# A change to a kernel

A Trainium2 kernel in raw Bass. Each change is traced through the code before it is run; then its result is given, and at the end why.

## The inputs

From the reference program:

~~~python
D_MODEL = 1024
BATCH = 1
SEQ = 256
DEPTH = 2
DEC_BATCH = 8
DEC_SEQ = 8
PAST_LEN = 2048
PAGE_SIZE = 128
PLE_DIM = 256
W_POOL = 512
POOL_WINDOWS = (2, 4, 8, 16)
N_POOL_GROUPS = 4
POOL_GROUP = W_POOL // N_POOL_GROUPS
POOL_BUF = max(POOL_WINDOWS) - 1
W_SCONV = 512
SCONV_K = 3
W_CCONV = 512
CCONV_K = 31
D_FF = 2816
N_BRANCH = 3
IN_COLS = W_POOL + 3 * W_SCONV + 2 * W_CCONV + N_BRANCH * D_MODEL
EPS = 1e-6
kernel_name = "hybrid_pool_shortconv_conformer_decoder_step"
~~~

The reference program's inputs, by name, type and shape:

~~~text
x_prompt: float32 [1, 256, 1024]
x_sample: float32 [8, 8, 1024]
p_prompt: float32 [2, 1, 256, 256]
p_sample: float32 [2, 8, 8, 256]
state_pool: float32 [2, 8, 15, 512]
state_sconv: float32 [2, 8, 2, 512]
state_cconv: float32 [2, 8, 30, 512]
g_f1_pre: float32 [2, 1024]
w_f1_gate: float32 [2, 1024, 2816]
w_f1_up: float32 [2, 1024, 2816]
w_f1_down: float32 [2, 2816, 1024]
g_f1_post: float32 [2, 1024]
g_mix_pre: float32 [2, 1024]
w_in: float32 [2, 1024, 6144]
pool_w: float32 [2, 4, 128, 128]
pool_scale: float32 [2, 512]
w_pool_out: float32 [2, 512, 1024]
sc_conv: float32 [2, 3, 512]
w_sc_out: float32 [2, 512, 1024]
cf_conv: float32 [2, 31, 512]
cf_conv_b: float32 [2, 512]
cf_ln_g: float32 [2, 512]
cf_ln_b: float32 [2, 512]
w_cf_out: float32 [2, 512, 1024]
w_o: float32 [2, 1024, 1024]
g_mix_post: float32 [2, 1024]
g_f2_pre: float32 [2, 1024]
w_f2_gate: float32 [2, 1024, 2816]
w_f2_up: float32 [2, 1024, 2816]
w_f2_down: float32 [2, 2816, 1024]
g_f2_post: float32 [2, 1024]
g_ple_pre: float32 [2, 1024]
w_ple_gate: float32 [2, 1024, 1024]
w_ple_proj: float32 [2, 256, 1024]
g_ple_post: float32 [2, 1024]
g_final: float32 [1024]
~~~

## The kernel

This version passes the check below. Parts that the changes do not touch are left out, as marked.

~~~python
from contextlib import ExitStack
import concourse.bass as bass
from concourse import mybir
F32 = mybir.dt.float32
F32R = mybir.dt.float32r
ALU = mybir.AluOpType
ACT = mybir.ActivationFunctionType
P = 128
DEPTH = 2
D = 1024
DFF = 2816
W = 512
PLE = 256
SEQ, NSEQ, SLEN = 256, 8, 8
T = SEQ + NSEQ * SLEN
TPAD = 384
DT, FT, WT, PT = D // P, DFF // P, W // P, PLE // P
EPS = 1e-6
CK, SK, WMAX = 31, 3, 16
CH, SH, AH = CK - 1, SK - 1, WMAX - 1
def padded(h):
    return h + SEQ + NSEQ * (h + SLEN)
PHASES = [("f1_up", FT // 2, DT), ("f1_dn", DT // 2, FT // 2),
# ... lines 24 to 28 left out
PAIRS = {n: p for n, p, _ in PHASES}
# ... lines 30 to 39 left out
_SQ = [("post1", DT), ("pre1", DT), ("ln", WT), ("post2", DT), ("pre2", DT),
       ("post3", DT), ("pre3", DT), ("post4", DT), ("pre4", DT)]
SQ0 = {n: sum(k for _, k in _SQ[:i]) for i, (n, _) in enumerate(_SQ)}
NSQ = sum(k for _, k in _SQ)
STAT = {n: i for i, (n, _) in enumerate(_SQ)}
NSTAT = len(_SQ)
X0 = {"b1": 0, "m": DT, "b2": 2 * DT, "b3": 3 * DT, "b4": 4 * DT}
NX = 5 * DT
# ... lines 48 to 56 left out
_COLS = [("g_f1_post", DT), ("g_mix_pre", DT), ("g_mix_post", DT), ("g_f2_pre", DT), ("g_f2_post", DT),
         ("g_ple_pre", DT), ("g_ple_post", DT), ("g_next", DT), ("pool_scale", WT), ("cf_conv_b", WT),
         ("cf_ln_g", WT), ("cf_ln_b", WT), ("sc_conv", SK * WT), ("cf_conv", CK * WT)]
COL = {n: sum(k for _, k in _COLS[:i]) for i, (n, _) in enumerate(_COLS)}
NCOL = sum(k for _, k in _COLS)
# ... lines 62 to 66 left out
def trunk(nc, x, par, side, early, streams, y, states):
    with ExitStack() as ctx:
        def sb(name, cols, dt=F32, where=ctx):
            return where.enter_context(nc.sbuf_tensor(name, [P, *cols], dt))
        def sem(name):
            return ctx.enter_context(nc.semaphore(name))
# ... lines 73 to 81 left out
        sg = sb("sg", [RING3, T])
        sq = sb("sq", [2, T])
# ... lines 84 to 86 left out
        cur = sb("cur", [NCOL])
# ... lines 88 to 99 left out
        with ExitStack() as ffn:
            mid_hi = sb("mid_hi", [FT, T], F32R, ffn)
            mid_lo = sb("mid_lo", [FT, T], F32R, ffn)
# ... lines 103 to 106 left out
        cc = sb("cc", [WT, T])
        y0_hi = sb("y0_hi", [WT, T], F32R)
        y0_lo = sb("y0_lo", [WT, T], F32R)
        y1_hi = sb("y1_hi", [WT, T], F32R)
        y1_lo = sb("y1_lo", [WT, T], F32R)
        gate = sb("gate", [DT, T])
        win = sb("win", [2, padded(AH)])
        pmf = sb("pmf", [T])
        ps = ctx.enter_context(nc.psum_tensor("ps", [P, 8, 512], F32))
        STATB = 7
# ... lines 117 to 122 stand in the diff
        const_ready = sem("const_ready")
        w_hi = sem("w_hi")
        w_lo = sem("w_lo")
# ... lines 126 to 131 stand in the diff
        rinv_ready = sem("rinv_ready")
        bc_full = sem("bc_full")
        rb_ready = sem("rb_ready")
        par_ready = sem("par_ready")
        step_t = sem("step_t")
        h_ready = sem("h_ready")
        xhi_ready = sem("xhi_ready")
        x_ready = sem("x_ready")
        sig = sem("sig")
        swi = sem("swi")
        mid_ready = sem("mid_ready")
# ... lines 143 to 151 left out
        pw_hi_ready = sem("pw_hi_ready")
        poolw_done = sem("poolw_done")
# ... lines 154 to 167 stand in the diff
        y_ready = sem("y_ready")
        tick = sem("tick")
        block = ctx.enter_context(nc.Block())
        def v_half(L, ph, pair, j):
            return L * NHALF + 4 * (PAIR0[ph] + pair) + j + 1
# ... lines 173 to 181 stand in the diff
            return L * NSIG + SIG0[name] + m + 1
        def prompt(t):
# ... lines 184 to 190 left out
        def part(i, buf, hist_rows, tile, at):
            row = buf[:, tile, :]
            return pad_sample(row, hist_rows, at) if i else pad_prompt(row, hist_rows, at)
        def tok(i, row):
            return sample(row) if i else prompt(row)
# ... lines 196 to 210 stand in the diff
                sp.wait_ge(pw_split, L * 2 + 2)
                sp.dma_start(hist[:, 0:PT * T + WT * P], early[bass.ds(L, 1), :, :].rearrange("a p n -> (a p) n")).then_inc(early_in, 16)
                for ph, n, _ in PHASES:
                    if ph == "f1_dn":
                        sp.wait_ge(pw_split, L * 2 + 4)
# ... lines 216 to 226 stand in the diff
                whi, wlo = w_hi_sb[:, w, n:n + P], w_lo_sb[:, w, n:n + P]
                pe.matmul(out, whi, rhs_hi, start=start, stop=False, skip_group_check=True)
                pe.matmul(out, whi, rhs_lo, start=False, stop=False, skip_group_check=True)
# ... lines 230 to 251 stand in the diff
                        products(ps[:, FIRST_BANKS[j], 0:T], j, k * P, x_hi[:, k, :], x_lo[:, k, :], k == 0, False)
                for j in range(4):
                    for k in range(half, DT):
                        if j == 0:
# ... lines 256 to 295 stand in the diff
                    for c in range(2):
                        q = 2 * j + c
                        pe.wait_ge(moved, v_moved(L, ph, q) - 4)
                        for k in range(kt):
                            mm = products(ps[:, q % 4, 0:T], j, k * 2 * P + c * P, rhs_hi[:, k, :], rhs_lo[:, k, :],
# ... lines 301 to 317 stand in the diff
                pe.wait_ge(yb_ready, L * WT + WT)
                narrow(L, "out0", WT, y0_hi, y0_lo)
                pair_of_x(L, "gate1", 0, v_moved(L, "gate1", 0))
# ... lines 321 to 364 stand in the diff
                if j % 2 == 0:
                    act.wait_ge(raw_in[j // 2], (L * NPAIR + PAIR0[ph] + pair + 1) * 16)
                act.wait_ge(halves_done, v_half(L, ph, pair, j))
# ... lines 368 to 389 stand in the diff
                    act.activation(x_hi[:, m, :], h[:, m, :], ACT.Copy,
                                   scale=cur[:, COL[gain] + m:COL[gain] + m + 1]).then_inc(xhi_ready, 1)
                    square(h[:, m, :], L, name, m, m % 2)
# ... lines 393 to 401 stand in the diff
            def up_step(L, ph, nxt, pair, prev_pair):
                for j in range(4):
                    split(L, nxt, pair, j)
                    if j % 2 == 1:
# ... lines 406 to 415 stand in the diff
                up_step(L, up, dn, 0, PAIRS[up] - 1)
# ... lines 417 to 434 left out
            def gates(L, ph, group, name, m0, nxt, pair):
                for j in range(4):
                    split(L, nxt, pair, j)
# ... lines 438 to 458 stand in the diff
                act.wait_ge(par_ready, L + 1)
                ffn(L, "f1_up", "f1_dn", "glu", "post1", "g_f1_post")
                boundary(L, 0, "post1", "pre1", "g_mix_pre")
                for pair in range(2):
                    nxt = [("glu", 1), ("short", 0)][pair]
# ... lines 464 to 480 left out
                for j in range(4):
                    split(L, "gate1", 1, j)
                    sigmoid(gate[:, j, :], ga[:, j % 2, :], L, "gate1", j)
# ... lines 484 to 490 stand in the diff
                    sigmoid(gate[:, 4 + j, :], ga[:, j % 2, :], L, "gate1b", j)
                for j in range(4):
# ... lines 493 to 527 stand in the diff
                ffn(L, "f2_up", "f2_dn", "pg", "post3", "g_f2_post")
                boundary(L, 2, "post3", "pre3", "g_ple_pre")
                gates(L, "pg", "pg", "pg", 0, "pg", 1)
                for j in range(4):
                    split(L, "pp", 0, j)
                    sigmoid(gate[:, 4 + j, :], ga[:, j % 2, :], L, "pg", 4 + j)
# ... lines 534 to 541 stand in the diff
        @block.vector
        def _(dve):
            def split(L, ph, pair, j):
                dve.wait_ge(w_hi, v_half(L, ph, pair, j))
                n = HALF[ph]
# ... lines 547 to 565 stand in the diff
                            dve.wait_ge(h_ready, L * 4 * DT + n * DT + i - 1)
                        dve.tensor_tensor(ga[:, i % 2, :], f[:, i, :], bc, ALU.mult).then_inc(step_t, 1)
                    if i >= 2:
                        m = i - 2
                        dve.wait_ge(xhi_ready, v_x(L, b, m))
# ... lines 571 to 578 stand in the diff
                for j in range(4):
                    split(L, nxt, pair, j)
                    g = j // 2
                    dve.wait_ge(halves_done, v_half(L, ph, prev_pair, j) + 4)
                    if j % 2 == 0:
                        dve.wait_ge(mid_ready, L * 2 * FT + which * FT + 2 * prev_pair + g + 1)
# ... lines 585 to 593 stand in the diff
                    up_step(L, up, which, up, i, i - 1, range(4))
# ... lines 595 to 599 left out
            def gate_step(L, ph, group, pair, nxt, sname, m0, banks=range(4), taps=(), short=False):
                for j in range(4):
                    split(L, *nxt, j)
                    dve.wait_ge(halves_done, v_half(L, ph, pair, j) + 4)
                    dve.wait_ge(sig, v_sig(L, sname, m0 + j - 2))
                    move(ga[:, j % 2, :], banks[j])
                    if short:
                        short_gate(L, j)
                    if j < len(taps):
                        long_taps(L, taps[j])
# ... lines 610 to 625 left out
            def short_conv(L, t):
                dve.wait_ge(cv_ready, L * WT + t + 1)
                for k in range(SK):
                    c = COL["sc_conv"] + k * WT + t
                    for i in range(2):
                        src, dst = part(i, sbuf, SH, t, k), tok(i, f[:, t, :])
                        if k == 0:
                            dve.tensor_scalar(dst, src, cur[:, c:c + 1], None, ALU.mult).then_inc(c3, 1)
                        else:
                            dve.wait_ge(c3, L * NC3 + 2 * SK * t + 2 * (k - 1) + i + 1)
                            dve.scalar_tensor_tensor(dst, src, cur[:, c:c + 1], dst, ALU.mult, ALU.add).then_inc(c3, 1)
            def short_gate(L, t):
                dve.wait_ge(c3, L * NC3 + 2 * SK * (t + 1))
                dve.wait_ge(moved, v_moved(L, "bgate", t))
                dve.tensor_tensor(f[:, t, :], f[:, t, :], bg[:, t, :], ALU.mult).then_inc(c3, 1)
            dve.memset(ssq[:, T:TPAD], 0.0).then_inc(w_lo, 4)
            dve.memset(ones[:, :], 1.0).then_inc(moved, 4)
# ... lines 643 to 660 stand in the diff
                dve.wait_ge(par_ready, L + 1)
                ffn(L, "f1_up", "f1_dn", "glu", 0, "post1")
                boundary(L, 0, "b1", "post1", "pre1", "g_mix_pre")
                for n, (ph, pair, nxt) in enumerate([("glu", 0, ("glu", 1)), ("glu", 1, ("short", 0)),
                                                     ("short", 0, ("short", 1)), ("short", 1, ("pool", 0))]):
                    for j in range(4):
                        split(L, *nxt, j)
                        dve.wait_ge(halves_done, v_half(L, ph, pair, j) + 4)
# ... lines 669 to 689 left out
                for j in range(4):
                    split(L, "gate1", 0, j)
                    dve.wait_ge(halves_done, v_half(L, "out0", 0, j) + 4)
                    for m in (2 * j, 2 * j + 1):
# ... lines 694 to 708 stand in the diff
                            n = (b - 1) * DT + m
                            if n >= 2:
                                dve.wait_ge(added, L * 2 * DT + n - 1)
                            dve.tensor_tensor(gb[:, m % 2, :], ps[:, m % 4, 0:T], gate[:, m, :], ALU.mult).then_inc(moved, 1)
# ... lines 713 to 718 stand in the diff
                add_branch(1, ("gate2", 0), False)
                dve.wait_ge(ln_mean, L + 1)
# ... lines 721 to 752 stand in the diff
                gate_step(L, "pg", "pg", 0, ("pg", 1), "pg", 0, banks=FIRST_BANKS)
                gate_step(L, "pg", "pg", 1, ("pp", 0), "pg", 4)
                for m in range(DT):
                    if m % 2 == 0:
                        dve.wait_ge(halves_done, v_half(L, "pp", 0, m // 2) + 4)
                    dve.wait_ge(sig, v_sig(L, "pg", m))
# ... lines 759 to 767 stand in the diff
        @block.gpsimd
        def _(pool):
            def wait_alone(s, value):
                pool.wait_ge(s, value)
                pool.sem_inc(tick, 1)
# ... lines 773 to 802 left out
            def pooling(L, g):
# ... lines 804 to 829 left out
                pool.tensor_copy(y1_hi[:, g, :], pmf[:, :]).then_inc(pstep, 1)
                s += 1
                pool.wait_ge(pstep, n + s)
                pool.tensor_tensor(y1_lo[:, g, :], pmf[:, :], y1_hi[:, g, :].bitcast(F32), ALU.subtract).then_inc(pm_ready, 1)
                pool.wait_ge(pm_ready, L * WT + g + 1)
            pool.memset(ident[:, :], 0.0).then_inc(const_ready, 1)
# ... lines 836 to 841 stand in the diff
                               pattern=[[-1, P]], channel_multiplier=1).then_inc(const_ready, 1)
            pool.wait_ge(const_ready, 5)
            pool.memset(gb[:, 0, :], 0.0).then_inc(const_ready, 1)
            with pool.Fori(0, DEPTH) as L:
# ... lines 846 to 896 left out
                def add_branch(b):
                    for m in range(DT):
# ... lines 899 to 901 left out
                        pool.tensor_tensor(f[:, m, :], f[:, m, :], gb[:, m % 2, :], ALU.add).then_inc(added, 1)
                for t in range(1, WT):
# ... lines 904 to 906 left out
                    else:
# ... lines 908 to 922 stand in the diff
                    hidden(L, "f2_up", 1, i)
# ... lines 924 to 933 left out
def _layout(i):
# ... lines 935 to 937 left out
    for n in ("1", "2"):
        g = _tiles(i[f"w_f{n}_gate"], DT, FT).swapaxes(1, 2)
# ... lines 940 to 945 stand in the diff
    pairs = lambda a, b: np.stack([a, b], 2).reshape(DEPTH, 2 * WT, DT, P, P)
    gate = lambda n: z[:, 6 * WT + n * DT:6 * WT + (n + 1) * DT]
# ... lines 948 to 954 left out
    st["wo"] = _slots(_tiles(i["w_o"], DT, DT).swapaxes(1, 2))
    st["pg"] = _slots(_tiles(i["w_ple_gate"], DT, DT).swapaxes(1, 2))
# ... lines 957 to 960 left out
    nxt = np.concatenate([i["g_f1_pre"][1:], i["g_final"][None]])
    blocks = []
    for l in range(DEPTH):
        src = dict({n: i[n][l] for n, _ in _COLS if n != "g_next"}, g_next=nxt[l])
# ... lines 965 to 971 left out
    par = np.concatenate(blocks, 1)
# ... lines 973 to 1010 left out
~~~

## The check

Each version is built for the chip and then run in the instruction-level simulator with its race detector on. The run must end, and the outputs must be finite and agree with the reference within bounds. A version can fail by a data race, a semaphore race, a deadlock, NaN or inf, wrong values, a read of memory that it has not written, or a refusal by the build. The simulator fills memory that was never written with NaN and refuses most reads of bytes that still belong to an earlier tile.

## Change 1, to the kernel above

~~~diff
--- before.py
+++ after.py
@@ -117,6 +117,7 @@
         bc = ps[:, STATB, 64:64 + T]
         FIRST_BANKS = (4, 5, 6, 3)
         loaded = sem("loaded")
+        loaded_rest = sem("loaded_rest")
         raw_in = [sem("raw_in0"), sem("raw_in1")]
         early_in = sem("early_in")
         side_in = sem("side_in")
@@ -126,6 +127,7 @@
         halves_done = sem("halves_done")
         moved = sem("moved")
         squared = sem("squared")
+        f_out = sem("f_out")
         summed = sem("summed")
         stat_full = sem("stat_full")
         root_ready = sem("root_ready")
@@ -154,14 +156,17 @@
         ya_hi = sem("ya_hi")
         yb_ready = sem("yb_ready")
         yb_step = sem("yb_step")
-        yc_ready = sem("yc_ready")
+        silu_even = sem("silu_even")
+        silu_odd = sem("silu_odd")
+        yc_hi = sem("yc_hi")
+        yc_even = sem("yc_even")
+        yc_odd = sem("yc_odd")
         added = sem("added")
         ln_sum = sem("ln_sum")
         ln_mean = sem("ln_mean")
         ln_step = sem("ln_step")
         ln_sig = sem("ln_sig")
         ln_y = sem("ln_y")
-        yc_step = sem("yc_step")
         hist_in = sem("hist_in")
         staged = sem("staged")
         stored = sem("stored")
@@ -173,9 +178,11 @@
         def v_moved(L, ph, n):
             return L * NMOVED + MOVED0[ph] + n + 5
         def v_sq(L, name, m):
-            return DT + L * NSQ + SQ0[name] + m + 1
+            return L * NSQ + (m + 1 if name is None else DT + SQ0[name] + m + 1)
+        def v_f(L, n, m):
+            return (L * 4 + n) * DT + m + 3
         def v_stat(L, name):
-            return L * NSTAT + STAT[name] + 2
+            return L * NSTAT + (1 if name is None else STAT[name] + 2)
         def v_x(L, b, m):
             return DT + L * NX + X0[b] + m + 1
         def v_sig(L, name, m):
@@ -196,15 +203,18 @@
         @block.sync
         def _(sp):
             sp.dma_start(pars[:, :], par).then_inc(loaded, 16)
-            sp.dma_start(h[:, :, :], x.rearrange("p (k t) -> p k t", t=T)).then_inc(loaded, 16)
-            def load_pair(L, ph, pair):
+            for c in range(2):
+                k = slice(c * (DT // 2), (c + 1) * (DT // 2))
+                sp.dma_start(h[:, k, :], x.rearrange("p (k t) -> p k t", t=T)[:, k, :]).then_inc((loaded, loaded_rest)[c], 16)
+            def load_pair(L, ph, pair, layer=None):
                 src = streams[ph]
                 for s in range(2):
                     sp.wait_ge(w_lo, L * NHALF + 4 * (PAIR0[ph] + pair) + 2 * s + 2)
-                    row = (L * PAIRS[ph] + pair) * 2 + s
+                    row = ((L if layer is None else layer) * PAIRS[ph] + pair) * 2 + s
                     sp.dma_start(raw[:, 2 * s:2 * s + 2, 0:HALF[ph]],
                                  src[bass.ds(row, 1), :, :].rearrange("a p (h n) -> (a p) h n", h=2)
                                  ).then_inc(raw_in[s], 16)
+            load_pair(0, "f1_up", 0)
             with sp.Fori(0, DEPTH) as L:
                 sp.wait_ge(stored, L * 16 + 16)
                 sp.sem_inc(tick, 1)
@@ -216,11 +226,12 @@
                         sp.dma_start(hist[:, 0:sum(HISTORY)],
                                      side[bass.ds(L, 1), :, :].rearrange("a p n -> (a p) n")).then_inc(side_in, 16)
                     if n > 2:
-                        with sp.Fori(0, n) as i:
+                        with sp.Fori(1 if ph == "f1_up" else 0, n) as i:
                             load_pair(L, ph, i)
                     else:
                         for i in range(n):
                             load_pair(L, ph, i)
+                load_pair(L + 1, "f1_up", 0, layer=DEPTH - 1)
         @block.tensor
         def _(pe):
             def products(out, w, n, rhs_hi, rhs_lo, start, stop):
@@ -230,22 +241,26 @@
                 return pe.matmul(out, wlo, rhs_hi, start=False, stop=stop, skip_group_check=True)
             def wait_half(L, ph, pair, j):
                 pe.wait_ge(w_lo, v_half(L, ph, pair, j) + 4)
-            def pair_of_x(L, ph, pair, moved0, between={}, stat=None):
+            def pair_of_x(L, ph, pair, moved0, between={}, stat=None, banks_free=False, last=None, xl=None):
                 for j in range(4):
                     wait_half(L, ph, pair, j)
-                    if moved0 is not None:
+                    if j < 3 and banks_free:
+                        pass
+                    elif j == 3 and last is not None:
+                        pe.wait_ge(moved, last)
+                    else:
                         pe.wait_ge(moved, moved0 + j - 4)
                     for k in range(DT):
+                        if xl is not None and j == 0:
+                            pe.wait_ge(x_ready, xl + k + 1)
                         mm = products(ps[:, j, 0:T], j, k * P, x_hi[:, k, :], x_lo[:, k, :], k == 0, k == DT - 1)
                     mm.then_inc(halves_done, 1)
                     if j in between:
                         between[j](L, stat)
-            def first_pair(L, ph, xname, xl, moved0, stat=None):
+            def first_pair(L, ph, xl, stat):
                 half = DT // 2
                 for j in range(4):
                     wait_half(L, ph, 0, j)
-                if moved0 is not None:
-                    pe.wait_ge(moved, moved0 - 1)
                 for k in range(half):
                     pe.wait_ge(x_ready, xl + k + 1)
                     for j in range(4):
@@ -256,40 +271,36 @@
                             pe.wait_ge(x_ready, xl + k + 1)
                         mm = products(ps[:, FIRST_BANKS[j], 0:T], j, k * P, x_hi[:, k, :], x_lo[:, k, :], False, k == DT - 1)
                     mm.then_inc(halves_done, 1)
-                    if j == 1 and stat is not None:
-                        sums(*stat)
-                    if j == 2 and stat is not None:
-                        spread(*stat)
+                    if j == 1:
+                        sums(L, stat)
+                    if j == 2:
+                        spread(L, stat)
             def sums(L, name):
-                if name is None:
-                    pe.wait_ge(summed, DT)
-                    v = 1
-                else:
-                    n = WT if name == "ln" else DT
-                    pe.wait_ge(summed, v_sq(L, name, n - 1))
+                n = WT if name == "ln" else DT
+                pe.wait_ge(summed, v_sq(L, name, n - 1))
                 for t in range(3):
                     mm = pe.matmul(ps[:, STATB, t:t + 1], ssq[:, t * P:(t + 1) * P], ones[:, 0:1], start=True, stop=True)
                 mm.then_inc(stat_full, 1)
             def spread(L, name):
-                pe.wait_ge(rinv_ready, 1 if name is None else v_stat(L, name))
+                pe.wait_ge(rinv_ready, v_stat(L, name))
                 for t in range(3):
                     n = min(P, T - t * P)
                     mm = pe.matmul(ps[:, STATB, 64 + t * P:64 + t * P + n], rinv[:, t:t + 1].broadcast_to([P, P]),
                                    ident[:, 0:n], start=True, stop=True)
                 mm.then_inc(bc_full, 1)
-            def down(L, ph, which, moved_all, sq):
+            def down(L, ph, up, which, n):
                 with pe.Fori(0, PAIRS[ph]) as i:
-                    pe.wait_ge(moved, moved_all)
-                    for g in range(2):
-                        pe.wait_ge(squared, v_sq(L, sq, 2 * i + g - 2))
-                        for c in range(2):
-                            j = 2 * g + c
-                            wait_half(L, ph, i, j)
-                            pe.wait_ge(mid_ready, L * 2 * FT + which * FT + 2 + (c + 1) * (FT // 2))
-                            for k in range(FT // 2):
-                                m = c * (FT // 2) + k
-                                mm = products(ps[:, g, 0:T], j, k * P, mid_hi[:, m, :], mid_lo[:, m, :], m == 0, m == FT - 1)
-                            mm.then_inc(halves_done, 1)
+                    pe.wait_ge(moved, v_moved(L, up, 4 * PAIRS[up] - 3))
+                    for j in range(4):
+                        g, c = j % 2, j // 2
+                        wait_half(L, ph, i, j)
+                        if c == 0:
+                            pe.wait_ge(f_out, v_f(L, n, 2 * i + g - 2))
+                        pe.wait_ge(mid_ready, L * 2 * FT + which * FT + 2 + (c + 1) * (FT // 2))
+                        for k in range(FT // 2):
+                            m = c * (FT // 2) + k
+                            mm = products(ps[:, g, 0:T], j, k * P, mid_hi[:, m, :], mid_lo[:, m, :], m == 0, m == FT - 1)
+                        mm.then_inc(halves_done, 1)
             def narrow(L, ph, kt, rhs_hi, rhs_lo):
                 for j in range(4):
                     wait_half(L, ph, 0, j)
@@ -301,17 +312,16 @@
                                           k == 0, k == kt - 1)
                     mm.then_inc(halves_done, 1)
             pe.wait_ge(const_ready, 6)
-            sums(0, None)
-            spread(0, None)
             with pe.Fori(0, DEPTH) as L:
-                first_pair(L, "f1_up", "b4", L * NX, v_moved(L, "f1_up", 0))
-                with pe.Fori(1, PAIRS["f1_up"]) as i:
+                first_pair(L, "f1_up", L * NX, None)
+                pair_of_x(L, "f1_up", 1, v_moved(L, "f1_up", 4), banks_free=True)
+                with pe.Fori(2, PAIRS["f1_up"]) as i:
                     pair_of_x(L, "f1_up", i, v_moved(L, "f1_up", 4 * i))
-                down(L, "f1_dn", 0, v_moved(L, "f1_up", 4 * PAIRS["f1_up"] - 1), "post1")
+                down(L, "f1_dn", "f1_up", 0, 0)
                 sums(L, "post1")
                 spread(L, "post1")
-                first_pair(L, "glu", "b1", v_x(L, "b1", -1), None, (L, "pre1"))
-                pair_of_x(L, "glu", 1, v_moved(L, "glu", 4))
+                first_pair(L, "glu", v_x(L, "b1", -1), "pre1")
+                pair_of_x(L, "glu", 1, v_moved(L, "glu", 4), banks_free=True)
                 for ph in ("short", "pool", "bgate", "gate0"):
                     for i in range(PAIRS[ph]):
                         pair_of_x(L, ph, i, v_moved(L, ph, 4 * i))
@@ -321,44 +331,47 @@
                 pe.wait_ge(pw_split, L * 2 + 4)
                 for g in range(WT):
                     pe.wait_ge(pm_ready, L * WT + g + 1)
-                    pe.wait_ge(moved, v_moved(L, "poolw", g) - 4)
+                    if g == 3:
+                        pe.wait_ge(moved, v_moved(L, "gate1", 3))
+                    out = ps[:, FIRST_BANKS[g], 0:T]
                     whi, wlo = pw_hi[:, g * P:(g + 1) * P], pw_lo[:, g * P:(g + 1) * P]
-                    pe.matmul(ps[:, g, 0:T], whi, y1_hi[:, g, :], start=True, stop=False)
-                    pe.matmul(ps[:, g, 0:T], whi, y1_lo[:, g, :], start=False, stop=False)
-                    pe.matmul(ps[:, g, 0:T], wlo, y1_hi[:, g, :], start=False, stop=True).then_inc(poolw_done, 1)
-                pair_of_x(L, "gate1", 1, v_moved(L, "gate1b", 0))
+                    pe.matmul(out, whi, y1_hi[:, g, :], start=True, stop=False)
+                    pe.matmul(out, whi, y1_lo[:, g, :], start=False, stop=False)
+                    pe.matmul(out, wlo, y1_hi[:, g, :], start=False, stop=True).then_inc(poolw_done, 1)
+                pair_of_x(L, "gate1", 1, v_moved(L, "gate1", 4), last=v_moved(L, "poolw", 3))
                 pe.wait_ge(moved, v_moved(L, "poolw", WT - 1))
                 narrow(L, "out1", WT, y0_hi, y0_lo)
                 pe.wait_ge(ln_sum, L * (WT - 1) + WT - 1)
                 pe.matmul(bc, meanw[:, :], pmf[:, :], start=True, stop=True).then_inc(ln_mean, 1)
-                pair_of_x(L, "gate2", 0, v_moved(L, "gate2", 0))
-                pair_of_x(L, "gate2", 1, v_moved(L, "gate2", 4), {0: sums, 1: spread}, "ln")
-                pe.wait_ge(yc_ready, L * WT + WT)
+                pair_of_x(L, "gate2", 0, v_moved(L, "gate2", 0), {2: sums, 3: spread}, "ln")
+                pair_of_x(L, "gate2", 1, v_moved(L, "gate2", 4))
+                pe.wait_ge(yc_even, L * 2 + 2)
+                pe.wait_ge(yc_odd, L * 2 + 2)
                 narrow(L, "out2", WT, y1_hi, y1_lo)
-                first_pair(L, "wo", "m", v_x(L, "m", -1), v_moved(L, "out2", 8))
+                pair_of_x(L, "wo", 0, v_moved(L, "out2", 8), xl=v_x(L, "m", -1))
                 for j in range(4):
                     wait_half(L, "wo", 1, j)
-                    if j == 3:
-                        pe.wait_ge(squared, v_sq(L, "post2", 3))
+                    pe.wait_ge(f_out, v_f(L, 1, j))
                     for k in range(DT):
                         mm = products(ps[:, j, 0:T], j, k * P, x_hi[:, k, :], x_lo[:, k, :], k == 0, k == DT - 1)
                     mm.then_inc(halves_done, 1)
                 sums(L, "post2")
                 spread(L, "post2")
-                first_pair(L, "f2_up", "b2", v_x(L, "b2", -1), None, (L, "pre2"))
-                with pe.Fori(1, PAIRS["f2_up"]) as i:
+                first_pair(L, "f2_up", v_x(L, "b2", -1), "pre2")
+                pair_of_x(L, "f2_up", 1, v_moved(L, "f2_up", 4), banks_free=True)
+                with pe.Fori(2, PAIRS["f2_up"]) as i:
                     pair_of_x(L, "f2_up", i, v_moved(L, "f2_up", 4 * i))
-                down(L, "f2_dn", 1, v_moved(L, "f2_up", 4 * PAIRS["f2_up"] - 1), "post3")
+                down(L, "f2_dn", "f2_up", 1, 2)
                 sums(L, "post3")
                 spread(L, "post3")
-                first_pair(L, "pg", "b3", v_x(L, "b3", -1), None, (L, "pre3"))
-                pair_of_x(L, "pg", 1, v_moved(L, "pg", 4))
+                first_pair(L, "pg", v_x(L, "b3", -1), "pre3")
+                pair_of_x(L, "pg", 1, v_moved(L, "pg", 4), banks_free=True)
                 narrow(L, "pp", PT, p_hi[:, :].rearrange("p (k t) -> p k t", t=T),
                        p_lo[:, :].rearrange("p (k t) -> p k t", t=T))
                 sums(L, "post4")
                 spread(L, "post4")
-                sums(L, "pre4")
-                spread(L, "pre4")
+            sums(DEPTH, None)
+            spread(DEPTH, None)
         @block.scalar
         def _(act):
             def split(L, ph, pair, j):
@@ -368,22 +381,22 @@
                 n = HALF[ph]
                 act.activation(w_hi_sb[:, j, 0:n], raw[:, j, 0:n], ACT.Copy).then_inc(w_hi, 1)
             def square(src, L, name, m, par):
-                act.wait_ge(summed, v_sq(L, name, m - 2) if name else m - 1)
+                act.wait_ge(summed, v_sq(L, name, m - 2))
                 act.activation(sq[:, par, :], src, ACT.Square).then_inc(squared, 1)
             def finish_root(L, name):
-                act.wait_ge(stat_full, 1 if name is None else v_stat(L, name))
+                act.wait_ge(stat_full, v_stat(L, name))
                 twice = 4.0 if name in ("post1", "post3") else 1.0
                 width = W if name == "ln" else D
                 e = eps[:, 1:2] if twice == 4.0 else eps[:, 0:1]
                 act.activation(root[:, :], ps[:, STATB, 0:3], ACT.Sqrt, bias=e, scale=twice / width).then_inc(root_ready, 1)
             def keep_rb(L, name):
-                act.wait_ge(bc_full, 1 if name is None else v_stat(L, name))
+                act.wait_ge(bc_full, v_stat(L, name))
                 act.activation(rb[:, :], bc, ACT.Copy).then_inc(rb_ready, 1)
-            def out_of_psum(src, L, name, m, par, gain):
+            def output(src, L, name, m, par, gain):
+                square(src, L, name, m, par)
                 act.activation(f[:, bass.ds(m, 1), :] if not isinstance(m, int) else f[:, m, :], src, ACT.Copy,
                                scale=cur[:, bass.ds(COL[gain] + m, 1)] if not isinstance(m, int)
-                               else cur[:, COL[gain] + m:COL[gain] + m + 1])
-                square(src, L, name, m, par)
+                               else cur[:, COL[gain] + m:COL[gain] + m + 1]).then_inc(f_out, 1)
             def chase(L, b, gain, name, n):
                 for m in range(DT):
                     act.wait_ge(h_ready, L * 4 * DT + n * DT + m + 1)
@@ -393,9 +406,10 @@
             def boundary(L, n, post, pre, gain):
                 finish_root(L, post)
                 chase(L, None, gain, pre, n)
-                finish_root(L, pre)
-                act.preload_act_table(ACT.Sigmoid)
-                keep_rb(L, pre)
+                if n < 3:
+                    finish_root(L, pre)
+                    act.preload_act_table(ACT.Sigmoid)
+                    keep_rb(L, pre)
             def sigmoid(out, src, L, ph, n):
                 act.wait_ge(moved, v_moved(L, ph, n))
                 act.activation(out, src, ACT.Sigmoid).then_inc(sig, 1)
@@ -406,10 +420,10 @@
                         sigmoid(sg[:, j // 2, :], ga[:, j // 2, :], L, ph, 4 * prev_pair + j - 1)
             def down_step(L, ph, nxt, pair, prev_pair, name, gain):
                 for j in range(4):
+                    if j >= 2:
+                        act.wait_ge(halves_done, v_half(L, ph, prev_pair, j) + 4)
+                        output(ps[:, j % 2, 0:T], L, name, 2 * prev_pair + j % 2, j % 2, gain)
                     split(L, nxt, pair, j)
-                    if j % 2 == 1:
-                        act.wait_ge(halves_done, v_half(L, ph, prev_pair, j) + 4)
-                        out_of_psum(ps[:, j // 2, 0:T], L, name, 2 * prev_pair + j // 2, j // 2, gain)
             def ffn(L, up, dn, after, name, gain):
                 with act.Fori(1, PAIRS[up]) as i:
                     up_step(L, up, up, i, i - 1)
@@ -438,21 +452,24 @@
                     sigmoid(gate[:, m0 + j, :], ga[:, j % 2, :], L, group, j)
                     if ph != "pg":
                         product3(L)
-            act.wait_ge(loaded, 32)
             act.wait_ge(const_ready, 6)
             act.preload_act_table(ACT.Sqrt)
             for m in range(DT):
+                if m == 0:
+                    act.wait_ge(loaded, 32)
+                if m == DT // 2:
+                    act.wait_ge(loaded_rest, 16)
                 act.activation(x_hi[:, m, :], h[:, m, :], ACT.Copy,
                                scale=pars[:, FIRST_G + m:FIRST_G + m + 1]).then_inc(xhi_ready, 1)
                 if m >= 2:
                     act.wait_ge(summed, m - 1)
                 act.activation(sq[:, m % 2, :], h[:, m, :], ACT.Square).then_inc(squared, 1)
-            finish_root(0, None)
-            keep_rb(0, None)
-            act.preload_act_table(ACT.Sigmoid)
+            for j in range(4):
+                split(0, "f1_up", 0, j)
             with act.Fori(0, DEPTH) as L:
-                for j in range(4):
-                    split(L, "f1_up", 0, j)
+                finish_root(L, None)
+                act.preload_act_table(ACT.Sigmoid)
+                keep_rb(L, None)
                 act.wait_ge(early_in, L * 16 + 16)
                 act.activation(p_hi[:, :], p_raw, ACT.Copy).then_inc(pw_hi_ready, 1)
                 act.activation(pw_hi[:, :], pw_raw, ACT.Copy).then_inc(pw_hi_ready, 1)
@@ -484,7 +501,7 @@
                     product3(L)
                 for g in range(WT):
                     act.wait_ge(poolw_done, L * WT + g + 1)
-                    act.activation(y0_hi[:, g, :], ps[:, g, 0:T], ACT.Copy,
+                    act.activation(y0_hi[:, g, :], ps[:, FIRST_BANKS[g], 0:T], ACT.Copy,
                                    scale=cur[:, COL["pool_scale"] + g:COL["pool_scale"] + g + 1]).then_inc(ya_hi, 1)
                 for j in range(4):
                     split(L, "out1", 0, j)
@@ -493,35 +510,39 @@
                     split(L, "gate2", 0, j)
                 for j in range(4):
                     split(L, "gate2", 1, j)
-                    act.wait_ge(ln_step, L * 3 * WT + j + 1)
-                    square(cc[:, j, :], L, "ln", j, j % 2)
+                    if j < 2:
+                        for t in (2 * j, 2 * j + 1):
+                            act.wait_ge(ln_step, L * 3 * WT + t + 1)
+                            square(cc[:, t, :], L, "ln", t, t % 2)
                     sigmoid(gate[:, j, :], ga[:, j % 2, :], L, "gate2", j)
-                act.preload_act_table(ACT.Sqrt)
-                finish_root(L, "ln")
-                act.preload_act_table(ACT.Sigmoid)
+                    if j == 2:
+                        act.preload_act_table(ACT.Sqrt)
+                        finish_root(L, "ln")
+                        act.preload_act_table(ACT.Sigmoid)
+                for t in range(WT):
+                    act.wait_ge(ln_step, L * 3 * WT + WT + t + 1)
+                    act.activation(sg[:, t, :], cc[:, t, :], ACT.Sigmoid,
+                                   scale=cur[:, COL["cf_ln_g"] + t:COL["cf_ln_g"] + t + 1],
+                                   bias=cur[:, COL["cf_ln_b"] + t:COL["cf_ln_b"] + t + 1]).then_inc(ln_sig, 1)
                 for j in range(4):
                     split(L, "out2", 0, j)
-                    act.wait_ge(ln_step, L * 3 * WT + WT + j + 1)
-                    if j >= 2:
-                        act.wait_ge(yc_ready, L * WT + j - 1)
-                    act.activation(sg[:, j % 2, :], cc[:, j, :], ACT.Sigmoid,
-                                   scale=cur[:, COL["cf_ln_g"] + j:COL["cf_ln_g"] + j + 1],
-                                   bias=cur[:, COL["cf_ln_b"] + j:COL["cf_ln_b"] + j + 1]).then_inc(ln_sig, 1)
                     sigmoid(gate[:, 4 + j, :], ga[:, j % 2, :], L, "gate2", 4 + j)
-                for j in range(4):
-                    split(L, "wo", 0, j)
+                    if j < 2:
+                        for t in (j, j + 2):
+                            act.wait_ge((silu_even, silu_odd)[j], L * 2 + t // 2 + 1)
+                            act.activation(y1_hi[:, t, :], cc[:, t, :], ACT.Copy).then_inc(yc_hi, 1)
+                for j in range(4):
                     for m in (2 * j, 2 * j + 1):
+                        if m % 2:
+                            split(L, "wo", 0, j)
                         act.wait_ge(added, L * 2 * DT + DT + m + 1)
                         act.activation(x_hi[:, m, :], f[:, m, :], ACT.Copy).then_inc(xhi_ready, 1)
                 act.preload_act_table(ACT.Sqrt)
-                for j in range(4):
-                    split(L, "wo", 1, j)
-                    act.wait_ge(halves_done, v_half(L, "wo", 0, j) + 4)
-                    out_of_psum(ps[:, FIRST_BANKS[j], 0:T], L, "post2", j, j % 2, "g_mix_post")
-                for j in range(4):
-                    split(L, "f2_up", 0, j)
-                    act.wait_ge(halves_done, v_half(L, "wo", 1, j) + 4)
-                    out_of_psum(ps[:, j, 0:T], L, "post2", 4 + j, j % 2, "g_mix_post")
+                for pair, nxt in ((0, ("wo", 1)), (1, ("f2_up", 0))):
+                    for j in range(4):
+                        act.wait_ge(halves_done, v_half(L, "wo", pair, j) + 4)
+                        output(ps[:, j, 0:T], L, "post2", 4 * pair + j, j % 2, "g_mix_post")
+                        split(L, *nxt, j)
                 boundary(L, 1, "post2", "pre2", "g_f2_pre")
                 act.wait_ge(staged, L * 6 + 6)
                 act.dma_start(states[bass.ds(L, 1), :, :].rearrange("a p n -> (a p) n"), hist[:, :]).then_inc(stored, 16)
@@ -534,8 +555,12 @@
                 act.preload_act_table(ACT.Sqrt)
                 for m in range(DT):
                     act.wait_ge(moved, v_moved(L, "pp", m))
-                    out_of_psum(gate[:, m, :], L, "post4", m, m % 2, "g_ple_post")
+                    output(gate[:, m, :], L, "post4", m, m % 2, "g_ple_post")
+                    if m % 2:
+                        split(L + 1, "f1_up", 0, m // 2)
                 boundary(L, 3, "post4", "pre4", "g_next")
+            finish_root(DEPTH, None)
+            keep_rb(DEPTH, None)
             act.wait_ge(y_ready, DT)
             act.dma_start(y, f[:, :, :].rearrange("p k t -> p (k t)")).then_inc(stored, 16)
             act.wait_ge(stored, 16 * DEPTH + 32)
@@ -547,19 +572,20 @@
                 dve.tensor_tensor(w_lo_sb[:, j, 0:n], raw[:, j, 0:n], w_hi_sb[:, j, 0:n].bitcast(F32),
                                   ALU.subtract).then_inc(w_lo, 1)
             def add_square(L, name, m, par):
-                dve.wait_ge(squared, v_sq(L, name, m) if name else m + 1)
+                dve.wait_ge(squared, v_sq(L, name, m))
                 first = isinstance(m, int) and m == 0
                 if first:
                     dve.tensor_copy(ssq[:, 0:T], sq[:, par, :]).then_inc(summed, 1)
                 else:
-                    dve.wait_ge(summed, v_sq(L, name, m - 1) if name else m)
+                    dve.wait_ge(summed, v_sq(L, name, m - 1))
                     dve.tensor_tensor(ssq[:, 0:T], ssq[:, 0:T], sq[:, par, :], ALU.add).then_inc(summed, 1)
             def invert(L, name):
-                dve.wait_ge(root_ready, 1 if name is None else v_stat(L, name))
+                dve.wait_ge(root_ready, v_stat(L, name))
                 dve.reciprocal(rinv[:, :], root[:, :]).then_inc(rinv_ready, 1)
             def boundary(L, n, b, post, pre, gain):
                 invert(L, post)
                 dve.wait_ge(bc_full, v_stat(L, post))
+                dve.wait_ge(f_out, v_f(L, n, DT - 1))
                 for i in range(DT + 2):
                     if i < DT:
                         if i >= 2:
@@ -571,8 +597,9 @@
                         dve.scalar_tensor_tensor(x_lo[:, m, :], h[:, m, :], cur[:, COL[gain] + m:COL[gain] + m + 1],
                                                  x_hi[:, m, :].bitcast(F32), ALU.mult, ALU.subtract).then_inc(x_ready, 1)
                         add_square(L, pre, m, m % 2)
-                invert(L, pre)
-                dve.wait_ge(rb_ready, L * 4 + n + 2)
+                if n < 3:
+                    invert(L, pre)
+                    dve.wait_ge(rb_ready, L * 4 + n + 2)
             def move(out, bank):
                 dve.tensor_tensor(out, ps[:, bank, 0:T], rb[:, :], ALU.mult).then_inc(moved, 1)
             def up_step(L, ph, which, nxt, pair, prev_pair, banks):
@@ -585,9 +612,9 @@
                     move((ga, gb)[j % 2][:, g, :], banks[j])
             def down_step(L, nxt, pair, prev_pair, name, peel=False):
                 for j in range(4):
+                    if j >= 2:
+                        add_square(L, name, 2 * prev_pair + j % 2, j % 2)
                     split(L, nxt, pair, j)
-                    if j % 2 == 1:
-                        add_square(L, name, 2 * prev_pair + j // 2, j // 2)
             def ffn(L, up, dn, after, which, name):
                 up_step(L, up, which, up, 1, 0, FIRST_BANKS)
                 with dve.Fori(2, PAIRS[up]) as i:
@@ -643,18 +670,22 @@
             dve.memset(meanw[:, :], 1.0 / W).then_inc(const_ready, 1)
             dve.memset(eps[:, 0:1], EPS).then_inc(const_ready, 1)
             dve.memset(eps[:, 1:2], 4 * EPS).then_inc(const_ready, 1)
-            dve.wait_ge(loaded, 32)
             for m in range(DT):
+                if m == 0:
+                    dve.wait_ge(loaded, 32)
+                if m == DT // 2:
+                    dve.wait_ge(loaded_rest, 16)
                 dve.wait_ge(xhi_ready, m + 1)
                 dve.scalar_tensor_tensor(x_lo[:, m, :], h[:, m, :], pars[:, FIRST_G + m:FIRST_G + m + 1],
                                          x_hi[:, m, :].bitcast(F32), ALU.mult, ALU.subtract).then_inc(x_ready, 1)
                 add_square(0, None, m, m % 2)
-            invert(0, None)
+            for j in range(4):
+                split(0, "f1_up", 0, j)
             with dve.Fori(0, DEPTH) as L:
+                dve.wait_ge(x_ready, L * NX + DT)
                 dve.tensor_copy(cur[:, :], pars[:, bass.ds(L * NCOL, NCOL)]).then_inc(par_ready, 1)
+                invert(L, None)
                 dve.wait_ge(rb_ready, L * 4 + 1)
-                for j in range(4):
-                    split(L, "f1_up", 0, j)
                 dve.wait_ge(pw_hi_ready, L * 2 + 2)
                 dve.tensor_tensor(p_lo[:, :], p_raw, p_hi[:, :].bitcast(F32), ALU.subtract).then_inc(pw_split, 1)
                 dve.tensor_tensor(pw_lo[:, :], pw_raw, pw_hi[:, :].bitcast(F32), ALU.subtract).then_inc(pw_split, 1)
@@ -694,15 +725,14 @@
                         dve.wait_ge(sig, v_sig(L, "gate0", m))
                         dve.tensor_tensor(f[:, m, :], ps[:, m % 4, 0:T], gate[:, m, :], ALU.mult).then_inc(moved, 1)
                     long_taps(L, 2)
-                gate_step(L, "gate1", "gate1", 0, ("gate1", 1), "gate1", 0, taps=(3, 3, 3, 3))
+                gate_step(L, "gate1", "gate1", 0, ("gate1", 1), "gate1", 0, taps=(3, 3, 2, 1))
                 for g in range(WT):
                     dve.wait_ge(ya_hi, L * WT + g + 1)
-                    dve.scalar_tensor_tensor(y0_lo[:, g, :], ps[:, g, 0:T], cur[:, COL["pool_scale"] + g:COL["pool_scale"] + g + 1],
+                    dve.scalar_tensor_tensor(y0_lo[:, g, :], ps[:, FIRST_BANKS[g], 0:T], cur[:, COL["pool_scale"] + g:COL["pool_scale"] + g + 1],
                                              y0_hi[:, g, :].bitcast(F32), ALU.mult, ALU.subtract).then_inc(moved, 1)
-                gate_step(L, "gate1", "gate1b", 1, ("out1", 0), "gate1", 4, taps=(3, 3))
+                gate_step(L, "gate1", "gate1b", 1, ("out1", 0), "gate1", 4, taps=(2, 3, 2, 2))
                 def add_branch(b, nxt, xlo):
                     for j in range(4):
-                        split(L, *nxt, j)
                         dve.wait_ge(halves_done, v_half(L, f"out{b}", 0, j) + 4)
                         for m in (2 * j, 2 * j + 1):
                             dve.wait_ge(sig, v_sig(L, f"gate{b}", m))
@@ -713,6 +743,7 @@
                         if xlo and j:
                             x_of_sum(2 * j - 2)
                             x_of_sum(2 * j - 1)
+                        split(L, *nxt, j)
                 def x_of_sum(m):
                     dve.wait_ge(xhi_ready, v_x(L, "m", m))
                     dve.tensor_tensor(x_lo[:, m, :], f[:, m, :], x_hi[:, m, :].bitcast(F32), ALU.subtract).then_inc(x_ready, 1)
@@ -721,32 +752,41 @@
                 for t in range(WT):
                     dve.tensor_tensor(cc[:, t, :], cc[:, t, :], bc, ALU.subtract).then_inc(ln_step, 1)
                 for j in range(4):
+                    if j == 3:
+                        invert(L, "ln")
                     split(L, "gate2", 1, j)
                     dve.wait_ge(halves_done, v_half(L, "gate2", 0, j) + 4)
                     dve.wait_ge(sig, v_sig(L, "gate2", j - 2))
                     move(ga[:, j % 2, :], j)
-                    add_square(L, "ln", j, j % 2)
-                invert(L, "ln")
+                    if j < 2:
+                        add_square(L, "ln", 2 * j, 0)
+                        add_square(L, "ln", 2 * j + 1, 1)
                 dve.wait_ge(bc_full, v_stat(L, "ln"))
                 for t in range(WT):
                     dve.tensor_tensor(cc[:, t, :], cc[:, t, :], bc, ALU.mult).then_inc(ln_step, 1)
+                for t in range(WT):
+                    dve.wait_ge(ln_sig, L * WT + t + 1)
+                    g, b = COL["cf_ln_g"] + t, COL["cf_ln_b"] + t
+                    dve.tensor_scalar(cc[:, t, :], cc[:, t, :], cur[:, g:g + 1], cur[:, b:b + 1], ALU.mult, ALU.add).then_inc(ln_step, 1)
+                for t in (0, 2):
+                    dve.wait_ge(ln_step, L * 3 * WT + 2 * WT + t + 1)
+                    dve.tensor_tensor(cc[:, t, :], cc[:, t, :], sg[:, t, :], ALU.mult).then_inc(silu_even, 1)
                 for j in range(4):
                     split(L, "out2", 0, j)
-                    dve.wait_ge(ln_sig, L * WT + j + 1)
-                    g, b = COL["cf_ln_g"] + j, COL["cf_ln_b"] + j
-                    dve.tensor_scalar(cc[:, j, :], cc[:, j, :], cur[:, g:g + 1], cur[:, b:b + 1], ALU.mult, ALU.add).then_inc(ln_step, 1)
                     dve.wait_ge(halves_done, v_half(L, "gate2", 1, j) + 4)
                     dve.wait_ge(sig, v_sig(L, "gate2", 4 + j - 2))
                     move(ga[:, j % 2, :], j)
+                    if j == 0:
+                        for t in (0, 2):
+                            dve.wait_ge(yc_hi, L * WT + t // 2 + 1)
+                            dve.tensor_tensor(y1_lo[:, t, :], cc[:, t, :], y1_hi[:, t, :].bitcast(F32), ALU.subtract).then_inc(yc_even, 1)
                 add_branch(2, ("wo", 0), True)
                 x_of_sum(DT - 2)
                 x_of_sum(DT - 1)
-                for j in range(4):
-                    split(L, "wo", 1, j)
-                    add_square(L, "post2", j, j % 2)
-                for j in range(4):
-                    split(L, "f2_up", 0, j)
-                    add_square(L, "post2", 4 + j, j % 2)
+                for pair, nxt in ((0, ("wo", 1)), (1, ("f2_up", 0))):
+                    for j in range(4):
+                        add_square(L, "post2", 4 * pair + j, j % 2)
+                        split(L, *nxt, j)
                 boundary(L, 1, "b2", "post2", "pre2", "g_f2_pre")
                 ffn(L, "f2_up", "f2_dn", "pg", 1, "post3")
                 boundary(L, 2, "b3", "post3", "pre3", "g_ple_pre")
@@ -759,9 +799,14 @@
                     dve.tensor_tensor(gate[:, m, :], ps[:, m % 4, 0:T], gate[:, m, :], ALU.mult).then_inc(moved, 1)
                     if m >= 2:
                         add_square(L, "post4", m - 2, m % 2)
+                    if m % 2 == 1 and m > 1:
+                        split(L + 1, "f1_up", 0, m // 2 - 1)
                 for m in (DT - 2, DT - 1):
                     add_square(L, "post4", m, m % 2)
+                split(L + 1, "f1_up", 0, 3)
                 boundary(L, 3, "b4", "post4", "pre4", "g_next")
+            invert(DEPTH, None)
+            dve.wait_ge(rb_ready, DEPTH * 4 + 1)
             for m in range(DT):
                 c = COL["g_next"] + m
                 dve.scalar_tensor_tensor(f[:, m, :], h[:, m, :], cur[:, c:c + 1], rb[:, :], ALU.mult, ALU.mult).then_inc(y_ready, 1)
@@ -836,6 +881,7 @@
             pool.memset(ga[:, 0, :], 0.0).then_inc(mid_ready, 2)
             pool.memset(ga[:, 1, :], 0.0).then_inc(halves_done, 4)
             pool.memset(gb[:, 1, :], 0.0).then_inc(stored, 16)
+            pool.memset(sg[:, 1, :], 0.0).then_inc(f_out, 2)
             pool.memset(sg[:, 0, :], 0.0).then_inc(pw_split, 2)
             pool.wait_ge(const_ready, 4)
             pool.affine_select(out=ident[:, :], in_=ident[:, :], compare_op=ALU.not_equal, fill=1.0, base=0,
@@ -908,15 +954,12 @@
                         pool.wait_ge(ln_sum, L * (WT - 1) + t - 1)
                     pool.tensor_tensor(pmf[:, :], cc[:, 0, :] if t == 1 else pmf[:, :], cc[:, t, :], ALU.add).then_inc(ln_sum, 1)
                 add_branch(1)
-                for t in range(WT):
-                    n = L * WT * 2 + 2 * t
+                for t in (1, 3):
                     pool.wait_ge(ln_step, L * 3 * WT + 2 * WT + t + 1)
-                    pool.tensor_tensor(pmf[:, :], cc[:, t, :], sg[:, t % 2, :], ALU.mult).then_inc(yc_step, 1)
-                    wait_alone(yc_step, n + 1)
-                    pool.tensor_copy(y1_hi[:, t, :], pmf[:, :]).then_inc(yc_step, 1)
-                    pool.wait_ge(yc_step, n + 2)
-                    pool.tensor_tensor(y1_lo[:, t, :], pmf[:, :], y1_hi[:, t, :].bitcast(F32), ALU.subtract).then_inc(yc_ready, 1)
-                    pool.wait_ge(yc_ready, L * WT + t + 1)
+                    pool.tensor_tensor(cc[:, t, :], cc[:, t, :], sg[:, t, :], ALU.mult).then_inc(silu_odd, 1)
+                for t in (1, 3):
+                    pool.wait_ge(yc_hi, L * WT + 2 + t // 2 + 1)
+                    pool.tensor_tensor(y1_lo[:, t, :], cc[:, t, :], y1_hi[:, t, :].bitcast(F32), ALU.subtract).then_inc(yc_odd, 1)
                 add_branch(2)
                 update_h(L, 1)
                 with pool.Fori(0, PAIRS["f2_up"]) as i:
@@ -940,6 +983,7 @@
         u = _tiles(i[f"w_f{n}_up"], DT, FT).swapaxes(1, 2)
         st[f"f{n}_up"] = _slots(np.stack([g, u], 2).reshape(DEPTH, 2 * FT, DT, P, P))
         d = _tiles(i[f"w_f{n}_down"], FT, DT).swapaxes(1, 2)
+        d = d.reshape(DEPTH, DT // 2, 2, 2, FT // 2, P, P).swapaxes(2, 3)
         st[f"f{n}_dn"] = _slots(d.reshape(DEPTH, 2 * DT, FT // 2, P, P))
     z = _tiles(i["w_in"], DT, 6 * WT + 3 * DT).swapaxes(1, 2)
     blk = lambda n: z[:, n * WT:(n + 1) * WT]
~~~

### Trace

1. Inventory, in diff order.
   - Semaphores: new `loaded_rest`, `f_out`, `silu_even`/`silu_odd`, `yc_hi`, `yc_even`/`yc_odd`; dropped `yc_ready`, `yc_step`.
   - Counters: `v_sq`, `v_stat` accept `None`; new `v_f`.
   - sync: `h` load in two halves; f1_up pair 0 prefetched before the loop and at each layer's end.
   - tensor: `moved` waits leave `first_pair`; `banks_free`, `last`, `xl` added; `down` reordered; poolw moves to banks 4,5,6,3; ln sums/spread move into gate2 pair 0; wo pair 0 moves to banks 0–3.
   - scalar/vector: square before copy in `output`; f1_up splits for L+1 inside pp; silu on `sg[:, t, :]`, t=0..3; taps (3,3,2,1) and (2,3,2,2).
   - gpsimd: `sg[:, 1, :]` memset gives `f_out` 2; odd silu tiles. Layout: down weights swap axes.

2. Statistics across layers. `pre4` is last in `_SQ`, so `v_sq(L,"pre4",m)` = DT + L·NSQ + (NSQ−DT) + m+1 = (L+1)·NSQ+m+1, equal to `v_sq(L+1,None,m)`. `v_stat(L,"pre4")` = 9L+10 = `v_stat(L+1,None)`. `rb_ready` now gets one from the loop head and three from boundaries 0–2: waits 4L+1, 4L+2..4, final 4·DEPTH+1. All match. The final `sums(DEPTH,None)` has its partners `finish_root(DEPTH,None)`, `invert(DEPTH,None)`, `keep_rb(DEPTH,None)`.

3. Prefetch. `load_pair(0,...)` waits `w_lo` 2 and 4; the ssq memset gives 4. `load_pair(L+1,"f1_up",0,layer=DEPTH-1)` reads row PAIRS·2+s: layer 1 for L=0, a harmless repeat for L=1. The in-loop f1_up starts at 1. Both engines split `L+1` once per layer, so raw_in, w_hi and w_lo keep pace.
   Could the pp interleave deadlock? Scalar order: out0, out1, split0, out2, out3, split1, and so on. Vector at m=3 adds square 1, then needs split0, already issued; at m=7 it needs split2, after out5, which needs summed 3, given at m=5. Out7 needs summed 5, given at m=7; split 3 follows add_square 7. It drains.

4. Does removing `first_pair`'s `moved` wait free bank 3 too early? For f1_up at L=1, bank 3 last held pp q=7. Scalar `output` waits `v_moved(L,"pp",m)`; vector's boundary waits `f_out` for m=7, and PE waits `x_ready` produced after that. The chain closes it. Pair 1 with `banks_free` skips banks 0–2, whose earlier readers lie behind the same x_ready; j=3 waits `v_moved(...,4)-1`, which is item 3, the one in bank 3. For f2_up, bank 3 held wo pair 1, read by scalar and covered by the same `f_out` wait.

5. `down`. j=0..3 gives (g,c) = (0,0),(1,0),(0,1),(1,1). After `swapaxes(2, 3)` the slot index is 2c+g, which equals j. Two groups are open at once, but in banks 0 and 1, so one first matmul's clearing cannot reach the other: the Trainium skill's PSUM page limits a zero region to one 2 KiB bank. The `moved` wait on item 41 of 44 covers banks 0 and 1. `f_out` starts at 2; the wait is 2i+g+1, exactly the count after output 2(i−1)+g. For i=0 the waits 1 and 2 need only the memset's increment, and scalar's first increment comes after PE work behind those waits, so the two increment sources cannot be confused. The copy that increments `f_out` follows the square on ScalarE, whose queue the Trainium skill's PSUM page states is strict FIFO; the square's result is also waited on through `squared`.
   Scalar's first write to `sg[:, 1, :]` comes after `const_ready` 6, incremented by a gpsimd memset later than the sg memset.

6. poolw. Banks 4,5,6 last held glu pair 0, whose moves PE has long awaited. Bank 3 at g=3 waits gate1 item 3. gate1 pair 1 waits items 0,1,2 and, for j=3, poolw item 3. Scalar and vector both read `FIRST_BANKS[g]`, ordered by `ya_hi`. Vector reaches `y0_lo` without needing gate1 pair 1, so there is no cycle. Taps: old 12+6, new 9+9, the same 18 if the argument is a count; `long_taps` itself is left out.

7. ln inside gate2 pair 0. PE finishes j=2, then waits ln summed 3. Vector j=0 needs half 0, moves, adds squares 0,1; j=1 adds 2,3. Scalar issues squares 0,1 after its j=0 split, and 2,3 at j=1; sigmoid j needs a move that vector makes before its adds. PE then has sums, j=3, spread. Scalar's root follows sigmoid 2; vector inverts before split 3. No cycle. Bank 7: the squares wait for all subtractions of bc, so sums overwrites only consumed data.

8. Silu. `ln_step` is 4+4+4 per layer, still 3·WT. `tensor_scalar` in place waits `ln_sig` t. Scalar writes y1_hi in order 0,2,1,3: yc_hi 1,2,3,4. Vector waits t//2+1 = 1,2; gpsimd waits 2+t//2+1 = 3,4. Both match. y1 still being read by poolw? Scalar passed `poolw_done` earlier. Vector's j=0 move precedes its `yc_hi` wait, and scalar's sigmoid needs just that move. PE waits both `yc_even` and `yc_odd` at 2L+2.
   `sg[:, t, :]` needs four slots: RING3 is in a left-out line, so its size is not decided here. Earlier sg readers on gpsimd precede `ln_sum`, which leads to `ln_mean` and `ln_step`.

9. wo. Pair 0 waits out2 items 4..7, the banks' last contents; x_ready is waited in j=0 for every k. Scalar does x_hi 0, split 0, x_hi 1, x_hi 2, split 1; vector j=1 takes x_of_sum 0,1 after split 0, then split 1. Each side's need precedes the other's block. Pair 1 waits `v_f(L,1,j)`, the exact bank's output; `output` reads bank j to match.

10. Loop head. `cur` is overwritten after `x_ready` L·NX+DT; scalar's last reads of cur are behind `xhi_ready` and `f_out`. Rb is ready only after PE's spread in `first_pair`, whose weights were split before the loop. `loaded` 32 is pars plus the first half of h; m=4 waits `loaded_rest`.

11. Weighing. Every traced count agrees and no cycle appeared. The riskiest new access is bank reuse without a `moved` wait in `first_pair`/`banks_free`, closed by `pe.wait_ge(x_ready, xl + k + 1)` together with `dve.wait_ge(f_out, v_f(L, n, DT - 1))`. The unseen RING3 and `long_taps` are the remaining doubt. The forecast is a pass.

Verdict before the run: it passes the check (chance of passing: 77 in 100).

### Result

The version passed the check.

## Why change 1 passed

A near version failed with a data race:

~~~text
RaceCondition: Single-core race (core 0)
WRITE(cur) without proper synchronization with prior op READ(cur) which is DVE instruction #792, but this WRITE is only synchronized with DVE instructions through #791.
[cut]
~~~

From that version to this one:

~~~diff
--- before.py
+++ after.py
@@ -683,4 +683,5 @@
                 split(0, "f1_up", 0, j)
             with dve.Fori(0, DEPTH) as L:
+                dve.wait_ge(x_ready, L * NX + DT)
                 dve.tensor_copy(cur[:, :], pars[:, bass.ds(L * NCOL, NCOL)]).then_inc(par_ready, 1)
                 invert(L, None)
~~~

Layer L + 1 writes `cur` with `dve.tensor_copy(cur[:, :], ...)`. The last Vector read of `cur` in the layer before is in `boundary(L, 3, "b4", ...)`: the `scalar_tensor_tensor` for `x_lo` at m = 7. It increments `x_ready`.

The near version differs by one line, `dve.wait_ge(x_ready, L * NX + DT)`. The count fits: that read brings `x_ready` to v_x(L, "b4", 7) = 8 + 40L + 32 + 8 = 40(L+1) + 8, which is the wait's value in the next layer. For L = 0 the value is 8, met by the eight increments before the loop.

Without the line, the newest self-wait is likely the one in `add_square`, on `summed` for m = 6. That covers #791, while the read is #792. The message names the reader only as a DVE instruction; the m = 7 identification is likely.

The starting kernel ended every boundary with `invert(L, pre)` and a `rb_ready` wait. That chain ran through the later `add_square` at m = 7. The change keeps it for `n < 3` and puts the layer's `invert` after the copy.

The message shows the rule for these two Vector instructions: the write must be synchronized with the earlier read, on the same engine too. The Vector page measures only stale reads after writes, so harm on a chip from this race is not shown.

The trace in hindsight. Step 10 decided it: it cites "`cur` is overwritten after `x_ready` L·NX+DT". It names only scalar's reads of `cur`, though, and not the Vector read at m = 7 that the line orders, so the closure is partial. Step 11 put the greatest risk in bank reuse.

False in step 10: "whose weights were split before the loop". That holds for L = 0; for L = 1 they are split around the pp loop of layer 0 (Vector's fourth half just after it) by `split(L + 1, "f1_up", 0, ...)`.

The other counts recompute: `rb_ready` 4L+1 to 4L+4, `yc_hi` 1 to 4, taps 18 and 18.

Steps 6 and 8 left `long_taps` and `RING3` open as left-out lines; the pass settles both for the simulator.

To carry over. When a change moves a statistic's round trip from the end of a loop body to after the next trip's overwrite of a parameter buffer, check which wait now covers the last read of that buffer, including reads on the writing engine itself.
